# A change to a kernel

A Trainium2 kernel in raw Bass. Each change is traced through the code before it is run; then its result is given, and at the end why.

## The inputs

From the reference program:

~~~python
D_MODEL = 1024
BATCH = 1
SEQ = 1024
DEPTH = 1
DEC_BATCH = 8
DEC_SEQ = 4
PAST_LEN = 512
PAGE_SIZE = 128
N_META = 16
MIX_WIDTH = D_MODEL
POOL_WIDTH = MIX_WIDTH // 2
POOL_WINDOWS = (2, 4, 8, 16)
POOL_GROUP = POOL_WIDTH // len(POOL_WINDOWS)
POOL_HIST = max(POOL_WINDOWS) - 1
ATTN_WIDTH = MIX_WIDTH - POOL_WIDTH
HEAD_DIM = 64
N_HEADS = ATTN_WIDTH // HEAD_DIM
SB_BLOCK = 128
SB_BIAS_HI = -2.0
SB_BIAS_LO = -9.0
N_GROUPS = 4
EXPERTS_PER_GROUP = 8
N_EXPERTS = N_GROUPS * EXPERTS_PER_GROUP
TOP_K = 2
D_EXPERT = D_MODEL // 2
MOE_BLOCK = 64
EPS = 1e-6
kernel_name = 'hymba_pool_stickbreak_hmoe_step'
_drawn_inputs = setup_inputs
def setup_inputs(seed: int = 0) -> dict:
    key = jax.random.key(seed)
    ks = jax.random.split(key, 24)
    f32 = jnp.float32
    n_pages = PAST_LEN // PAGE_SIZE
    n_used = DEC_BATCH * n_pages
    n_phys = n_used + n_used // 4
    nrm = lambda k, shape, s: jax.random.normal(k, shape, f32) * s
    page_table = jax.random.permutation(ks[5], n_phys)[:n_used].reshape(DEC_BATCH, n_pages).astype(jnp.int32)
    sb_bias = jnp.broadcast_to(jnp.linspace(SB_BIAS_HI, SB_BIAS_LO, N_HEADS, dtype=f32), (DEPTH, N_HEADS)) + nrm(ks[20], (DEPTH, N_HEADS), 0.05)
    return {
        'x_prompt': nrm(ks[0], (BATCH, SEQ, D_MODEL), 1.0),
        'x_sample': nrm(ks[1], (DEC_BATCH, DEC_SEQ, D_MODEL), 1.0),
        'cache_k': nrm(ks[2], (DEPTH, n_phys, PAGE_SIZE, N_HEADS, HEAD_DIM), 1.0),
        'cache_v': nrm(ks[3], (DEPTH, n_phys, PAGE_SIZE, N_HEADS, HEAD_DIM), 1.0),
        'state_pool': nrm(ks[4], (DEPTH, DEC_BATCH, POOL_HIST, POOL_WIDTH), 1.0),
        'page_table': page_table,
        'meta_tokens': nrm(ks[6], (N_META, D_MODEL), 1.0),
        'norm_mix': 1.0 + nrm(ks[7], (DEPTH, D_MODEL), 0.02),
        'w_in': nrm(ks[8], (DEPTH, D_MODEL, POOL_WIDTH + 3 * ATTN_WIDTH), D_MODEL ** -0.5),
        'g_q': 1.0 + nrm(ks[9], (DEPTH, HEAD_DIM), 0.02),
        'g_k': 1.0 + nrm(ks[10], (DEPTH, HEAD_DIM), 0.02),
        'sb_bias': sb_bias,
        'w_pool': nrm(ks[11], (DEPTH, len(POOL_WINDOWS), POOL_GROUP, POOL_GROUP), POOL_GROUP ** -0.5),
        'pool_scale': 1.0 + nrm(ks[12], (DEPTH, POOL_WIDTH), 0.02),
        'w_out': nrm(ks[13], (DEPTH, MIX_WIDTH, D_MODEL), MIX_WIDTH ** -0.5),
        'norm_ffn': 1.0 + nrm(ks[14], (DEPTH, D_MODEL), 0.02),
        'w_group': nrm(ks[15], (DEPTH, D_MODEL, N_GROUPS), D_MODEL ** -0.5),
        'w_expert': nrm(ks[16], (DEPTH, D_MODEL, N_EXPERTS), D_MODEL ** -0.5),
        'w_gate': nrm(ks[17], (DEPTH, N_EXPERTS, D_MODEL, D_EXPERT), D_MODEL ** -0.5),
        'w_up': nrm(ks[18], (DEPTH, N_EXPERTS, D_MODEL, D_EXPERT), D_MODEL ** -0.5),
        'w_down': nrm(ks[19], (DEPTH, N_EXPERTS, D_EXPERT, D_MODEL), D_EXPERT ** -0.5),
    }
def setup_inputs(seed=0):
    import zlib
    import numpy as np
    out = dict(_drawn_inputs(seed))
    spreads = {}
    factors = {'g_q': 23.775, 'pool_scale': 2.938, 'norm_ffn': 3.341}
    for name, (base, spread) in spreads.items():
        noise = np.random.default_rng([zlib.crc32(name.encode()), seed]).standard_normal(out[name].shape)
        drawn = base * np.exp(spread * noise) if base else spread * noise
        out[name] = __import__('jax').numpy.asarray(drawn.astype(out[name].dtype))
    for name, factor in factors.items():
        out[name] = (out[name] * factor).astype(out[name].dtype)
    return out
~~~

## The kernel

This version passes the check below. Parts that the changes do not touch are left out, as marked.

~~~python
import math
import concourse.bass as bass
from concourse import mybir
F32 = mybir.dt.float32
F32R = mybir.dt.float32r
I32 = mybir.dt.int32
U32 = mybir.dt.uint32
ACT = mybir.ActivationFunctionType
ALU = mybir.AluOpType
AXX = mybir.AxisListType.X
P = 128
D = 1024
KT = D // P
SEQ, META = 1024, 16
TP = SEQ + META
DB, DS = 8, 4
TS = DB * DS
T = TP + TS
NT = -(-T // P)
ROWS = [min(P, T - P * t) for t in range(NT)]
LAST = NT - 1
TAILP = TP - P * LAST
H, HD = 8, 64
HP = H // 2
PW = 512
AW = H * HD
WINDOWS = (2, 4, 8, 16)
NG = len(WINDOWS)
HIST = 15
# ... lines 30 to 37 left out
PIECES = [(0, 512), (512, 512), (1024, T - 1024)]
UCOLS = -(-T // 3)
UPIECES = [(UCOLS * i, min(UCOLS, T - UCOLS * i)) for i in range(3)]
NE, NGRP, EPG = 32, 4, 8
F = D // 2
FT = F // P
CAP = 96
OVB = 2 * T // CAP
NBLK = NE + OVB
# ... lines 47 to 53 stand in the diff
assert BATCHES[-1][1] == NT
def row0(t):
    return P * t
class Chain:
    def __init__(self, eng, sem):
        self.eng, self.sem, self.n = eng, sem, 0
# ... lines 60 to 68 left out
def hybrid_step(nc, x_prompt, x_sample, cache_k, cache_v, state_pool, page_table, meta_tokens,
                norm_mix, w_in, g_q, g_k, sb_bias, w_pool, pool_scale, w_out, norm_ffn,
                w_group, w_expert, w_gate, w_up, w_down,
                y_all, k_all, v_all, pool_p, pool_s):
    base = 16512
    end = 229344
    def place(name, shape, dtype, at):
        size = 4
        for n in shape[1:]:
            size *= n
        size = -(-size // 32) * 32
        assert base <= at and at + size <= end, (name, at, size, end)
        return nc.alloc_sbuf_tensor_at(name, shape, dtype, offset=at), at + size
    at_x = base
    xh, at = place("xh", [P, KT, T], F32R, at_x)
    xl, at_w = place("xl", [P, KT, T], F32R, at)
# ... lines 85 to 97 left out
    qT, at = place("qT", [P, HP, T], F32, at_q)
    kT, at = place("kT", [P, HP, T], F32, at)
    junk, _ = place("junk", [P, D], F32, at_q)
    vv, at_m = place("vv", [P, NT, AW], F32, at)
    xt = []
    at = at_m
    for i in range(3):
        tns, at = place(f"xt{i}", [P, D], F32, at)
        xt.append(tns)
    gmix, at = place("gmix", [P, D], F32, at)
# ... lines 108 to 120 left out
    at_c = at
    wp_sb, at = place("wp_sb", [P, NG, P], F32, at_c)
    hist, at = place("hist", [P, PW], F32, at)
    up_rows, at = place("up_rows", [TAILP, PW], F32, at)
    us_rows, at = place("us_rows", [TS, PW], F32, at)
# ... lines 126 to 133 left out
    smp_mask, at = place("smp_mask", [P, DB // SQ, ROWS[-1]], F32, at)
# ... lines 135 to 140 left out
    pt_sb, at = place("pt_sb", [1, DB * NPG], I32, at)
    at_u = at
    u_ext, at = place("u_ext", [P, NG, 16 + TP], F32, at_m)
    es, at = place("es", [P, NG, DB, 20], F32, at)
    d_tail, at = place("d_tail", [P, NG, ROWS[-1]], F32, at)
    wsmall = []
    for i in range(2):
        tns, at = place(f"wsmall{i}", [P, DB, 20], F32, at)
        wsmall.append(tns)
    assert at <= at_c
    wsum, at = [], at_u
# ... lines 152 to 155 left out
    v_up = [place(f"v_up{i}", [P, AW], F32, at_u + 4 * AW * i)[0] for i in range(NVS)]
    unseen, at = place("unseen", [P, NK], F32, at_w)
    qz, at = place("qz", [P, HP, DB, 32], F32, at)
    dv_tail, at = place("dv_tail", [TAILP, AW], F32, at)
    o_sb, at = place("o_sb", [P, AW], F32, at)
# ... lines 161 to 178 left out
    at_k = [at_u, at_m + 512]
    pgk = [place(f"pgk{i}", [PAGE, SQ, NPG, P], F32, at_k[i])[0] for i in range(2)]
    pgv = [place("pgv0", [PAGE, SQ, AW], F32, at_m + 512 + slot)[0], vv[:, NPG:NPG + SQ, :]]
    assert at_m + 512 + 2 * slot <= at_m + 4 * NG * (16 + TP) and NARROW == P * NPG
    kTs = [x[:, :, NARROW:NARROW + PAST] for x in (qT, kT)]
    w_r, at = place("w_r", [P, KT, NGRP + NE], F32, at_u + 4 * D)
    lg, at_b = place("lg", [P, NT, NGRP + NE], F32, at)
    xmid, at_e = place("xmid", [P, NT, D], F32, at_q)
# ... lines 187 to 192 left out
    wo_lo = [place("wo_lo0", [P, KT, CG], F32R, at_u)[0]]
# ... lines 194 to 199 left out
    assert at_m + 512 + 2 * w_part <= at_c and at_e + 2 * w_part <= at_m + 512
    size = 4 * KT * F
# ... lines 202 to 204 left out
    w_ring = [place(f"w_ring{n}", [P, KT, F], F32, at)[0] for n, at in enumerate(at_ring)]
    assert 3 * size == 6 * 8 * KT * P
    assert at_w + 3 * size <= at_q and at_q + 3 * size <= at_e + size
    xg, xeT, yo = [], [], []
    at = at_e + size
    for i in range(2):
        tns, at = place(f"xg{i}", [P, D], F32, at)
        xg.append(tns)
    at_x2 = at
    for i in range(2):
        tns, at = place(f"xeT{i}", [P, KT, CAP], F32, at)
        xeT.append(tns)
    at_a = at
    assert at_a + 6400 <= at_ss
    at = at_c
# ... lines 220 to 226 stand in the diff
    gffn, at = place("gffn", [P, D], F32, at_u)
    nT = [place(f"nT{i}", [P, KT, P], F32, at_e + 4 * D * i)[0] for i in range(2)]
    junk2, at = place("junk2", [P, D], F32, at_e + 8 * D)
    assert at <= at_e + size
    def table(at, limit, shapes):
        found = []
        for nm, shape, dt in shapes:
            tns, at = place(nm, shape, dt, at)
            found.append(tns)
        assert at <= limit, (at, limit)
        return found
    row_oh, rhs, prod, tmp32, ek, le = table(at_x2, at_a, (
        ("row_oh", [P, 2, NB, CAP], F32), ("rhs", [P, 2, NB, 2 * NE], F32), ("prod", [P, 2, NB, NE], F32),
        ("tmp32", [P, NB, NE], F32), ("ek", [P, 2, NB, NE], F32), ("le", [P, NB, EPG], F32)))
    (before, ones, io_row, io4, io8, jt, tok, prow, gmx, goh, gex, gw, oh, mx, gt, rk, tr, rsum, eb, bsum) = table(at_a, at_ss, (
        ("before", [P, P], F32), ("ones", [P, P], F32), ("io_row", [P, P], F32), ("io4", [P, NGRP], F32),
        ("io8", [P, EPG], F32), ("jt", [P, OVMAX], F32), ("tok", [P, NT], F32), ("prow", [P, 1], F32), ("gmx", [P, NT], F32),
        ("goh", [P, NT, NGRP], F32), ("gex", [P, NT, NGRP], F32), ("gw", [P, NT], F32), ("oh", [P, 2, NT, EPG], F32),
        ("mx", [P, 2, NT], F32), ("gt", [P, 2, NT], F32), ("rk", [P, 2, NT], F32), ("tr", [P, 2, NT], F32),
        ("rsum", [P, NT], F32), ("eb", [P, NT, NE], F32), ("bsum", [P, NT, NE], F32)))
    (tab, gtab, nov, ovend, ovst, ovm, ovmi, gidx0, gidx1, sidx0, sidx1, gcol0, gcol1) = table(at_b, end, (
        ("tab", [CAP, NCOL], I32), ("gtab", [CAP, NCOL], F32),
        ("nov", [P, NE], F32), ("ovend", [P, NE], F32), ("ovst", [P, NE], F32), ("ovm", [1, 32], F32), ("ovmi", [1, 32], I32),
# ... lines 250 to 256 stand in the diff
        ("ov", [P, 2 * NT], F32), ("trw", [P, 2, NT], F32)))
    bank = nc.alloc_psum_tensor("bank", [P, 8, 512], F32)
    xT_ps = bank[:, 0:2, :].rearrange("p b (c n) -> p (b c) n", n=P)
# ... lines 260 to 301 left out
    NSG = DB // SQ
# ... lines 303 to 327 left out
    ring_at = {what: n for n, (what, _) in enumerate(ring)}
    def freed_by(n):
        eng = ring[n][1]
        return eng, len([1 for _, e in ring[:n + 1] if e == eng])
# ... lines 332 to 343 left out
    def sem(name):
        return nc.alloc_semaphore(name)
# ... lines 346 to 413 left out
    s_xr = [sem(f"residual_loaded{t}") for t in range(NT)]
    s_wo = sem("w_out_product")
# ... lines 416 to 422 stand in the diff
    s_n2 = sem("ffn_normed")
    s_n2T = sem("ffn_transposed")
# ... lines 425 to 428 left out
    s_yst = sem("residual_stored")
# ... lines 430 to 436 left out
    s_ovp = sem("overflow_tables_product")
    s_tab = sem("tables_ready")
# ... lines 439 to 445 stand in the diff
    s_xc = sem("block_right_copied")
    s_hT = sem("hidden_transposed")
    s_hl = sem("hidden_copied")
    s_gp = sem("gate_and_up_product")
# ... lines 450 to 457 stand in the diff
    s_pool = sem("pool_chain")
    order = [("v", 0), ("v", 1), ("k", 0), ("k", 1), ("q", 0), ("q", 1), ("u", 0), ("u", 1)]
    first_col = {"u": 0, "q": PW, "k": PW + AW, "v": PW + 2 * AW}
# ... lines 461 to 468 left out
    assert all(kind == "v" for kind, _, _ in steps[:NV])
# ... lines 470 to 478 left out
    tab_ps = bank[0:CAP, 7, 0:2 * NE]
    ov_ps = bank[0:CAP, 3, 0:2 * NOVC]
# ... lines 481 to 486 left out
    def logit_ps(t):
        return bank[:, 6, 0:NGRP + NE]
# ... lines 489 to 498 left out
        return 1 + i + 1 + 2 * ((i + 1) // 3)
    k_scr = nc.dram_tensor("k_scr", [DB, NPG, PAGE, AW], F32).ap()
# ... lines 501 to 507 stand in the diff
    w_out_v = w_out.rearrange("(kt p) e -> p kt e", p=P)
    LANE = 32
    LANES = CAP // LANE
    FA = F // 2
    DA = 3 * D // 4
    assert CAP == 3 * LANE
    def gate_ps(i):
        return bank[0:CAP, 2 + i, :]
    def up_left_ps(i):
        return bank[0:CAP, 4 + i, 0:FA]
    def up_right_ps(i, g):
        b, lo = ((2 + i, 0), (2 + i, FA), (4 + i, 0))[g]
        return bank[CAP:P, b, lo:lo + FA]
    y_left_ps = bank[0:CAP, 6, :]
    y_mid_ps = bank[0:CAP, 7, 0:DA - 512]
    def y_right_ps(g):
        b, lo = ((6, 0), (6, D - DA), (7, 0))[g]
        return bank[CAP:P, b, lo:lo + D - DA]
    def rows_of(g):
        return slice(LANE * g, LANE * g + LANE)
    hT_ps = bank[:, 0, 0:FT * CAP].rearrange("p (f n) -> p f n", f=FT)
    parts = []
    for b in range(NE + 1):
# ... lines 531 to 536 stand in the diff
    def weights_of(b, i, j):
        w = w_ring[slot_of(b, i, j)][:, :, :]
        return w if j < 2 else w.rearrange("p (f a) n -> p f (a n)", a=KT // FT)
    def loaded(b, i, j):
        turns = {len([c for c in range(3 * NE) if c % NWS == n]) for n in OVER[i]}
        assert type(b) is int or len(turns) == 1
        return 16 * (parts.index((b, j)) // NWS + 1) if type(b) is int else 8 * (b - i) + 16 * (max(turns) + 1 - NE // 2)
    def used(b, half):
        return 8 * b + 4 * half + 4
    def since(eng, sem, value):
        if not (type(value) is int and value <= 0):
            eng.wait_ge(sem, value)
    def blocks(eng, first, body, last, resume, further):
# ... lines 550 to 555 left out
        n_over = eng.value_load(ovmi[0:1, OVB:OVB + 1], min_val=0, max_val=OVB)
        with eng.If(n_over > 0):
            resume()
            with eng.Fori(0, OVB // 2) as i:
                for k in range(2):
                    with eng.If(n_over > 2 * i + k):
                        further(k, 2 * i + k + NE)
    blk = nc.Block()
    with nc.allow_non_contiguous_dma(reason="small vectors and broadcasts"), blk as block:
        @block.sync
        def _(sp):
# ... lines 567 to 586 left out
            def copy_page(n):
                src, dst = ((cache_k, k_scr), (cache_v, v_scr))[n // (DB * NPG)]
                b, j = n // NPG % DB, n % NPG
                page = sp.value_load(pt_sb[0:1, b * NPG + j:b * NPG + j + 1], min_val=0, max_val=cache_k.shape[0] - 1)
                sp.dma_start(dst[b, j].rearrange("(a p) d -> a p d", a=1),
                             src[bass.ds(page, 1), :, :, :].rearrange("a p h d -> a p (h d)")).then_inc(s_cp, 16)
            def load_v_up(t):
# ... lines 594 to 596 left out
                if t == 0:
                    sp.dma_start(dst[1:P, :], v_all[0:P - 1, :]).then_inc(loaded, 16)
                elif t < LAST:
                    sp.dma_start(dst[:, :], v_all[P * t - 1:P * t + P - 1, :]).then_inc(loaded, 16)
                else:
                    sp.dma_start(dst[0:TAILP, :], v_all[P * t - 1:TP - 1, :]).then_inc(loaded, 16)
            load_x(0)
            sp.dma_start(gmix[:, :], norm_mix.to_broadcast([P, D])).then_inc(s_const, 16)
# ... lines 605 to 613 left out
            for s in range(NS):
# ... lines 615 to 633 left out
                if s == NV:
                    sp.dma_start(hist[0:DB * HIST, :], state_pool.rearrange("b h w -> (b h) w")).then_inc(s_hld, 16)
# ... lines 636 to 646 left out
                if s >= NV:
                    while pages < min(2 * DB * NPG, 2 * (s - NV + 1)):
# ... lines 649 to 651 left out
            sp.dma_start(pool_p, up_rows[TAILP - HIST:TAILP, :]).then_inc(s_ust, 16)
            sp.dma_start(u_scr, us_rows[:, :]).then_inc(s_uscr, 16)
            sp.dma_start(pool_s[:, 0:HIST - DS, :], state_pool[:, DS:HIST, :]).then_inc(s_ust, 16)
            sp.wait_ge(s_cp, 16 * 2 * DB * NPG)
# ... lines 656 to 669 left out
            sp.dma_start(pool_s[:, HIST - DS:HIST, :],
# ... lines 671 to 710 left out
            sp.dma_start(gffn[:, :], norm_ffn.to_broadcast([P, D])).then_inc(s_wr, 16)
            sp.dma_start(w_r[:, :, 0:NGRP], w_group.rearrange("(p kt) e -> p kt e", p=P)).then_inc(s_wr, 16)
            sp.dma_start(w_r[:, :, NGRP:NGRP + NE], w_expert.rearrange("(p kt) e -> p kt e", p=P)).then_inc(s_wr, 16)
            def load_half(j, e, b, i, half):
                part = (gate_v, up_v, down_v)[j][slice(e, e + 1) if type(e) is int else bass.ds(e, 1)].rearrange("a p k f -> (a p) k f")
                dst = weights_of(b, i, j)
                h = dst.shape[1] // 2
                k = slice(h * half, h * half + h)
                sp.dma_start(dst[:, k, :], part[:, k, :]).then_inc(s_wl[slot_of(b, i, j)][half], 16)
            def load_part(q):
# ... lines 721 to 727 stand in the diff
                    sp.wait_ge(s_dp if j == 2 else s_gp, used(b, half))
            def load_pair(q):
                for half in range(2):
# ... lines 731 to 737 stand in the diff
                    for j in range(2):
                        load_half(j, e, b, i, half)
# ... lines 740 to 748 stand in the diff
                    sp.wait_ge(s_wo, len(wsteps))
                    load_part(5)
                sp.wait_ge(s_n2, t + 1)
                sp.dma_start(n_scr[row0(t):row0(t) + r, :], xg[t % 2][0:r, :]).then_inc(s_nst[t % 2], 16)
                sp.dma_start(y_all[row0(t):row0(t) + r, :], xmid[0:r, t, :]).then_inc(s_yst, 16)
                if t in (1, 3, 5):
# ... lines 755 to 765 stand in the diff
            load_part(9)
            q = NWS
            while q < len(parts):
# ... lines 769 to 776 left out
            n_over = sp.value_load(ovmi[0:1, OVB:OVB + 1], min_val=0, max_val=OVB)
            with sp.If(n_over > 0):
                with sp.Fori(0, OVB // 2) as i:
                    for k in range(2):
                        with sp.If(n_over > 2 * i + k):
                            e = sp.value_load(ovmi[0:1, bass.ds(2 * i + k, 1)], min_val=0, max_val=NE - 1)
# ... lines 783 to 786 left out
            sp.wait_ge(s_sc, 16 * NE)
        @block.gpsimd
        def _(pool):
# ... lines 790 to 828 left out
            def diff(g):
# ... lines 830 to 835 left out
                while n < w:
                    dst, dsts = wsum[k % 2], wsmall[k % 2]
                    chain.done(pool.tensor_tensor(dst[:, 2 * n - 1:16 + TP], src[:, 2 * n - 1:16 + TP],
                                                  src[:, n - 1:16 + TP - n], ALU.add))
                    chain.done(pool.tensor_tensor(dsts[:, :, 2 * n - 1 + 1:20], srcs[:, :, 2 * n - 1 + 1:20],
                                                  srcs[:, :, n:20 - n], ALU.add))
# ... lines 842 to 853 left out
                pool.tensor_tensor(u[:, 0:lo], sums[:, 0:lo], u[:, 0:lo], ALU.subtract).then_inc(s_d, 1)
                pool.wait_ge(s_d, g + 1)
            for g in range(NG):
# ... lines 857 to 864 stand in the diff
                                          base=0, pattern=[[1, P]], channel_multiplier=-1))
            for out, pattern, first, mult in ((tok[:, :], [[P, NT]], -T, 1), (io4[:, :], [[1, NGRP]], -NGRP, 0),
                                              (io8[:, :], [[1, EPG]], -EPG, 0), (io_row[:, :], [[1, P]], 0, 0),
                                              (jt[:, :], [[CAP, OVMAX]], CAP, 0)):
                chain.link(pool.iota(out, pattern, base=first, channel_multiplier=mult,
                                     allow_small_or_imprecise_dtypes=True))
# ... lines 871 to 877 stand in the diff
                if b >= 2:
                    pool.wait_ge(s_xt, b - 1)
# ... lines 880 to 908 stand in the diff
            with pool.If(n_over > 0):
                for b in range(3):
# ... lines 911 to 922 stand in the diff
            def square(t):
                r = ROWS[t]
# ... lines 925 to 931 left out
            def norm_stages(i):
                if 1 <= i <= NT:
                    t, r = i - 1, ROWS[i - 1]
                    act.wait_ge(s_xT, t + 1)
                    act.activation(xh[:, :, row0(t):row0(t) + r], xT_ps[:, :, 0:r], ACT.Copy).then_inc(s_xh, 1)
# ... lines 937 to 944 left out
            def split_hi(n):
# ... lines 946 to 948 left out
                act.activation(w_hi[n % 2][:, :, :], w_raw[n % 2][:, :, :], ACT.Copy).then_inc(s_whi, 1)
# ... lines 950 to 953 left out
            for s in range(NS + 4):
# ... lines 955 to 959 left out
                if s < NV:
                    _, half, t = steps[s]
                    r = ROWS[t]
                    act.wait_ge(s_pr, s + 1)
                    act.activation(vv[0:r, t, half * CG:half * CG + CG], proj_ps(s)[0:r, :], ACT.Copy).then_inc(s_v, 1)
# ... lines 965 to 978 left out
                if 4 <= m < NQK + 4:
# ... lines 980 to 983 left out
                    act.activation(dst[:, 2 * half:2 * half + 2, row0(t):row0(t) + r],
                                   head_ps(m - 4)[:, :, 0:r], ACT.Copy).then_inc(s_ke, 1)
# ... lines 986 to 1006 left out
            act.activation(es[:, :, :, 1:16],
                           bank[:, 6, 0:NG * DB * HIST].rearrange("p (g b i) -> p g b i", g=NG, b=DB),
                           ACT.Copy).then_inc(s_uc, 1)
            for i, (g, piece) in enumerate(usteps):
# ... lines 1011 to 1015 left out
                if piece < 2:
                    act.activation(u_ext[:, g, 16 + lo:16 + lo + n], ps[:, 0:n], ACT.Copy).then_inc(s_uc, 1)
                else:
                    act.activation(u_ext[:, g, 16 + lo:16 + TP], ps[:, 0:TP - lo], ACT.Copy).then_inc(s_uc, 1)
                    act.activation(es[:, g, :, 16:20], ps[:, TP - lo:T - lo].rearrange("p (b j) -> p b j", j=DS),
                                   ACT.Copy).then_inc(s_uc, 1)
                    act.activation(us_cols[:, g, :], ps[:, TP - lo:T - lo], ACT.Copy).then_inc(s_uc, 1)
# ... lines 1023 to 1026 left out
            act.activation(up_rows[:, :], bank[0:TAILP, 6, :], ACT.Copy).then_inc(s_ur, 1)
            act.activation(us_rows[:, :], bank[0:TS, 7, :], ACT.Copy).then_inc(s_ur, 1)
# ... lines 1029 to 1040 left out
            def copy_keys(k, j):
# ... lines 1042 to 1045 left out
                act.activation(kTs[k % 2][:, j, :], bank[:, 4 + n % 2, :], ACT.Copy).then_inc(s_te, 1)
            def copy_sample_weights(g):
                for j in range(2):
# ... lines 1049 to 1052 left out
                    if j == 0:
                        act.activation(smp_wT[:, 0:NPG, :], t_ps(n), ACT.Copy).then_inc(s_te, 1)
                    else:
                        act.activation(smp_wT[0:ROWS[-1], NPG, :], t_ps(n)[0:ROWS[-1], 0, :], ACT.Copy).then_inc(s_te, 1)
            def copy_sample_o(g):
# ... lines 1058 to 1060 left out
                act.activation(o_sb[:, :], o_smp_ps, ACT.Copy).then_inc(s_os, 1)
# ... lines 1062 to 1096 left out
            def hi_o(t):
# ... lines 1098 to 1100 left out
                act.activation(cat_tile(HI, t)[:, HP:KT, 0:r], o_ps(t)[:, :, 0:r], ACT.Copy).then_inc(s_oh, 1)
            def split_out_hi(n):
# ... lines 1103 to 1108 left out
                act.activation(wo_hi[n][:, :, :], wo_raw[n][:, :, :], ACT.Copy).then_inc(s_woh, 1)
            for i in range(NU + 3):
# ... lines 1111 to 1134 left out
                if pool_slot(i) is not None:
# ... lines 1136 to 1149 left out
            for t in range(NT + 1):
                if t >= 1:
# ... lines 1152 to 1155 left out
                    act.activation(nT[i % 2][:, :, 0:r], norm_ps(i)[:, :, 0:r], ACT.Copy).then_inc(s_n2c, 1)
# ... lines 1157 to 1169 left out
            def block_left(b, i):
                act.wait_ge(s_xt, b + 1)
                since(act, s_gp, 8 * b - 8)
                act.activation(xeT[i][:, 0:KT // 2, :], xT_ps[:, 0:KT // 2, 0:CAP], ACT.Copy).then_inc(s_xe, 1)
            def silu(b, i):
                act.wait_ge(s_gp, 8 * b + 8)
                since(act, s_h, b)
                act.activation(sgl[:, :], gate_ps(i), ACT.Silu).then_inc(s_si, 1)
            def copy_hidden(b):
# ... lines 1179 to 1191 stand in the diff
                silu(0, 0)
            def block_act(i, b):
# ... lines 1194 to 1212 stand in the diff
        def _(dve):
            chain = Chain(dve, s_dve)
            def mean_square(t):
                c = slice(t % 2, t % 2 + 1)
                dve.wait_ge(s_ssq, t + 1)
                dve.tensor_scalar(ss[0:ROWS[t], c], ss[0:ROWS[t], c], 1.0 / D, EPS, ALU.mult, ALU.add).then_inc(s_ms, 1)
# ... lines 1219 to 1258 left out
            for s in range(NS + 1):
# ... lines 1260 to 1265 left out
                if 0 <= m < NQK:
                    r = ROWS[steps[s][2]]
                    dve.wait_ge(s_sq, m + 1)
                    chain.link(dve.reduce_sum(hs[0:r, m % 2, :], sq[m % 2][0:r, :].rearrange("p (h d) -> p h d", d=HD),
                                              axis=AXX))
                    dve.tensor_scalar(hs[0:r, m % 2, :], hs[0:r, m % 2, :], 1.0 / HD, EPS,
                                      ALU.mult, ALU.add).then_inc(s_hms, 1)
# ... lines 1273 to 1287 left out
            for g in range(NSG):
                chain.link(dve.tensor_scalar(pflt[:, 3:4], pflt[:, 1:2], float(DS), float(TAILP + DS * SQ * g), ALU.mult, ALU.add))
                chain.link(dve.tensor_tensor(pflt[:, 4:5], pflt[:, 3:4], pflt[:, 0:1], ALU.add))
# ... lines 1291 to 1293 left out
                chain.link(dve.tensor_scalar(smp_mask[:, g, :], smp_mask[:, g, :], -1.0, 1.0, ALU.mult, ALU.add))
# ... lines 1295 to 1413 left out
            def mark(q):
# ... lines 1415 to 1421 left out
                dve.tensor_tensor(gex[:, ts, :], lg[:, ts, 0:NGRP], wide(gmx[:, ts], NGRP), ALU.subtract).then_inc(s_gx, 1)
# ... lines 1423 to 1436 left out
                for t in range(lo, min(hi, LAST)):
# ... lines 1438 to 1440 left out
                    else:
                        last = dve.tensor_tensor(bsum[:, t + 1, :], bsum[:, t, :], eb[:, t, :], ALU.add)
                last.then_inc(s_eb, 1)
            def place_slots(q):
# ... lines 1445 to 1447 left out
                chain.link(dve.reduce_sum(gw[:, ts], gex[:, ts, :], axis=AXX))
                chain.link(dve.reciprocal(gw[:, ts], gw[:, ts]))
                chain.link(dve.tensor_scalar(gt[:, 0, ts], gt[:, 1, ts], 1.0, None, ALU.add))
# ... lines 1451 to 1460 left out
                chain.link(dve.reduce_sum(rk[:, :, ts], prod[:, :, 0:n, :], axis=AXX))
                rows = tok[:, ts].rearrange("p (x t) -> p x t", x=1).to_broadcast([P, 2, n])
                chain.done(dve.tensor_tensor(tr[:, :, ts], rows, rk[:, :, ts], ALU.subtract))
                slots = io_row[:, 0:CAP].rearrange("p (x y s) -> p x y s", x=1, y=1).to_broadcast([P, 2, n, CAP])
                chain.done(dve.tensor_tensor(row_oh[:, :, 0:n, :], slots, each(rk[:, :, ts], CAP), ALU.is_equal))
# ... lines 1466 to 1468 left out
            def norm_scale(t):
                r = ROWS[t]
                c = slice(t % 2, t % 2 + 1)
                if t == 0:
                    dve.wait_ge(s_wr, 48)
                    dve.wait_ge(s_zr, 1)
                dve.wait_ge(s_ssq2, t + 1)
                dve.tensor_scalar(ss[0:r, c], ss[0:r, c], 1.0 / D, EPS, ALU.mult, ALU.add).then_inc(s_ms2, 1)
# ... lines 1477 to 1487 left out
            for s, (n, t) in enumerate(wsteps):
# ... lines 1489 to 1496 left out
                dve.tensor_tensor(dst, out_ps(s)[0:r, :], dst, ALU.add).then_inc(s_xm, 1)
# ... lines 1498 to 1509 left out
            dve.tensor_scalar(tab[:, 0:NE], tab_ps[:, 0:NE], prow[0:CAP, :], None, ALU.add).then_inc(s_ix, 1)
            chain.link(dve.tensor_copy(gtab[:, 0:NE], tab_ps[:, NE:2 * NE]))
            chain.link(dve.tensor_tensor(cmp_[:, :, :], wide(count_ps, OVMAX), over(jt[:, :], NE), ALU.is_gt))
            chain.link(dve.reduce_sum(nov[:, :], cmp_[:, :, :], axis=AXX))
            chain.link(dve.tensor_tensor_scan(ovend[:, :], nov[:, :], nov[:, :], 0.0, ALU.add, ALU.bypass))
            chain.link(dve.tensor_tensor(ovst[:, :], ovend[:, :], nov[:, :], ALU.subtract))
            chain.link(dve.tensor_copy(ovm[0:1, OVB:OVB + 1], ovend[0:1, NE - 1:NE]))
            ends_ = ovend[0:1, :].rearrange("p (x e) -> p x e", x=1).to_broadcast([1, OVB, NE])
            blocks_ = io_row[0:1, 0:OVB].rearrange("p (o x) -> p o x", x=1).to_broadcast([1, OVB, NE])
            chain.link(dve.tensor_tensor(past[:, :, :], ends_, blocks_, ALU.is_le))
            chain.link(dve.reduce_sum(ovm[0:1, 0:OVB], past[:, :, :], axis=AXX))
            chain.link(dve.tensor_scalar(ovm[0:1, 0:OVB], ovm[0:1, 0:OVB], float(NE - 1), None, ALU.min))
            dve.tensor_copy(ovmi[0:1, 0:OVB + 1], ovm[0:1, 0:OVB + 1]).then_inc(s_tab, 1)
            def name_gather(b, i):
                dve.wait_ge(s_gl[i], 16 * (b // 2) if type(b) is int else 8 * (b - i))
# ... lines 1525 to 1531 stand in the diff
                since(dve, s_gp, 8 * b - 8)
# ... lines 1533 to 1539 stand in the diff
                    gates = gcol[i][:, 0:1]
                dve.wait_ge(s_gp, 8 * b + 8)
                dve.wait_ge(s_si, b + 1)
                since(dve, s_hT, b)
                def by_row(ap, rows, lo):
                    return ap[rows, lo:lo + FA].rearrange("t (p f) -> t p f", f=FT)
                wide_out = hid[:, :].rearrange("t (f p) -> t p f", f=FT)
                half = FA // FT
                dve.scalar_tensor_tensor(out=wide_out[:, 0:half, :], in0=by_row(sgl, slice(0, CAP), 0), scalar=gates,
                                         in1=up_left_ps(i).rearrange("t (p f) -> t p f", f=FT),
                                         op0=ALU.mult, op1=ALU.mult)
                for g in range(LANES):
                    rows = rows_of(g)
                    last = dve.scalar_tensor_tensor(out=wide_out[rows, half:P, :], in0=by_row(sgl, rows, FA),
                                                    scalar=gates[rows, :],
# ... lines 1555 to 1565 stand in the diff
                hidden(0, 0)
# ... lines 1567 to 1577 stand in the diff
                for k in range(2):
                    chain.done(dve.tensor_tensor(ek_ov[:, k, :, :].rearrange("p t (g e) -> p t g e", g=NGRP),
                                                 by_expert(oh[:, k, :, :]), by_group(goh[:, :, :]), ALU.mult))
# ... lines 1581 to 1583 left out
                chain.done(dve.reduce_sum(ov[:, :], mine, axis=AXX))
                chain.link(dve.tensor_tensor(cmp_ov[:, :, :], wide(all_(rk[:, :, :]), OVMAX), over(jt[:, :], 2 * NT), ALU.is_ge))
                chain.link(dve.reduce_sum(bk[:, :], cmp_ov[:, :, :], axis=AXX))
                chain.link(dve.scalar_tensor_tensor(out=all_(rw[:, :, :]), in0=bk[:, :], scalar=-float(CAP), in1=all_(rk[:, :, :]),
                                                    op0=ALU.mult, op1=ALU.add))
                rows = tok[:, :].rearrange("p (x t) -> p x t", x=1).to_broadcast([P, 2, NT])
                chain.done(dve.tensor_tensor(trw[:, :, :], rows, rw[:, :, :], ALU.subtract))
                chain.link(dve.tensor_tensor(ov[:, :], ov[:, :], bk[:, :], ALU.add))
                chain.link(dve.tensor_scalar(bk[:, :], bk[:, :], 0.0, None, ALU.is_gt))
                chain.link(dve.tensor_tensor(ov[:, :], ov[:, :], bk[:, :], ALU.mult))
                chain.link(dve.tensor_scalar(ov[:, :], ov[:, :], -1.0, None, ALU.add))
                chain.done(dve.tensor_tensor(row_ov[:, :, :], over(io_row[:, 0:CAP], 2 * NT), wide(all_(rw[:, :, :]), CAP), ALU.is_equal))
# ... lines 1596 to 1600 left out
                chain.done(dve.tensor_scalar(tab[:, NE:NCOL], ov_ps[:, 0:NOVC], prow[0:CAP, :], None, ALU.add))
                chain.link(dve.tensor_copy(gtab[:, NE:NCOL], ov_ps[:, NOVC:2 * NOVC]))
                for b in range(NE, NE + 3):
                    name_gather(b, b % 2)
                for b in range(NE, NE + 2):
                    block_right(b, b % 2)
            def further_dve(i, b):
# ... lines 1608 to 1614 stand in the diff
        def _(pe):
            def transpose_x(t):
                r = ROWS[t]
# ... lines 1618 to 1665 left out
            def transpose_history():
                pe.wait_ge(s_hld, 16)
                pe.wait_ge(s_ke, NQK)
                n = DB * HIST
# ... lines 1670 to 1964 left out
            def transpose_block(b, i, gathered):
                pe.wait_ge(s_gl[i], gathered)
                if not (type(b) is int and b == 0):
                    pe.wait_ge(s_xe, b)
                    pe.wait_ge(s_xc, b)
                for k in range(KT):
                    last = pe.transpose(xT_ps[:, k, 0:CAP], xg[i][0:CAP, k * P:(k + 1) * P], ident[0:CAP, 0:CAP])
                last.then_inc(s_xt, 1)
            def turns(b, i):
                return 16 * (b // 2 + 1) if type(b) is int else 8 * (b - i) + 16
            def gate_up_product(b, i, half):
                w = [weights_of(b, i, j) for j in range(2)]
                if half == 0:
                    pe.wait_ge(s_xe, b + 1)
                    pe.wait_ge(s_xc, b + 1)
                    since(pe, s_h, b - 1)
                for j in range(2):
                    pe.wait_ge(s_wl[slot_of(b, i, j)][half], loaded(b, i, j))
                for k in range(KT // 2 * half, KT // 2 * (half + 1)):
                    first, ends = k == 0, k == KT - 1
                    def right(g):
                        return pe.matmul(up_right_ps(i, g), xeT[i][:, k, rows_of(g)], w[1][:, k, FA:F],
                                         start=first and g != 1, stop=ends, skip_group_check=True)
                    for g in range(LANES):
                        pe.matmul(gate_ps(i)[rows_of(g), :], xeT[i][:, k, rows_of(g)], w[0][:, k, :],
# ... lines 1990 to 1992 left out
                    lasts = [pe.matmul(up_left_ps(i)[rows_of(g), :], xeT[i][:, k, rows_of(g)], w[1][:, k, 0:FA],
                                       start=first, stop=ends, skip_group_check=True) for g in range(LANES)]
# ... lines 1995 to 1997 left out
            def transpose_hidden(b):
                pe.wait_ge(s_h, b + 1)
                since(pe, s_hl, b)
                pe.wait_ge(s_xe, min(b + 2, NE) if type(b) is int else b + 2)
                for ft in range(FT):
                    last = pe.transpose(hT_ps[:, ft, :], hid[:, ft * P:(ft + 1) * P], ident[0:CAP, 0:CAP])
                last.then_inc(s_hT, 1)
# ... lines 2005 to 2011 stand in the diff
                        pe.wait_ge(s_wl[slot_of(b, i, 2)][ft // 2], loaded(b, i, 2))
                    first, ends = ft == 0, ft == FT - 1
                    def right(g):
                        return pe.matmul(y_right_ps(g), hT[:, ft, rows_of(g)], w[:, ft, DA:D],
                                         start=first and g != 1, stop=ends, skip_group_check=True)
                    for g in range(LANES):
                        pe.matmul(y_left_ps[rows_of(g), :], hT[:, ft, rows_of(g)], w[:, ft, 0:512],
# ... lines 2019 to 2021 left out
                    lasts = [pe.matmul(y_mid_ps[rows_of(g), :], hT[:, ft, rows_of(g)], w[:, ft, 512:DA],
                                       start=first, stop=ends, skip_group_check=True) for g in range(LANES)]
                    lasts.append(right(2))
                    if ft % 2 == 1:
                        for last in lasts:
                            last.then_inc(s_dp, 1)
# ... lines 2028 to 2057 left out
            def further_pe(i, b):
                for half in range(2):
                    gate_up_product(b, i, half)
                transpose_hidden(b)
# ... lines 2062 to 2068 stand in the diff
    import numpy as np
    import concourse.bacc as bacc
    from concourse.bass_utils import run_bass_kernel_spmd
    nc = bacc.Bacc("TRN2", target_bir_lowering=False, num_devices=1)
    arrays, args = {}, {}
    for name, value in inputs.items():
        a = np.ascontiguousarray(value)
        arrays[f"in_{name}"] = a
        ap = nc.dram_tensor(f"in_{name}", a.shape, mybir.dt.from_np(a.dtype), kind="ExternalInput").ap()
        args[name] = ap[0] if name in _LAYERED else ap
    for name, shape in _OUTS.items():
        args[name] = nc.dram_tensor(f"out_{name}", shape, F32, kind="ExternalOutput").ap()
# ... lines 2081 to 2083 left out
    return (y[META:TP].reshape(1, SEQ, D), y[TP:T].reshape(DB, DS, D),
            k[:TP].reshape(1, 1, TP, H, HD), v[:TP].reshape(1, 1, TP, H, HD), r["out_pool_p"].reshape(1, 1, HIST, PW),
            k[TP:].reshape(1, DB, DS, H, HD), v[TP:].reshape(1, DB, DS, H, HD),
            r["out_pool_s"].reshape(1, DB, HIST, PW))
~~~

## The check

Each version is built for the chip and then run in the instruction-level simulator with its race detector on. The run must end, and the outputs must be finite and agree with the reference within bounds. A version can fail by a data race, a semaphore race, a deadlock, NaN or inf, wrong values, a read of memory that it has not written, or a refusal by the build. The simulator fills memory that was never written with NaN and refuses most reads of bytes that still belong to an earlier tile. The race detector takes semaphore waits and drains, with what follows from them, as order. Queue order serves between TensorE's matmuls and transposes, except in the row-tile case below; on another engine it does not order a compute instruction's write after an earlier compute instruction's read, whatever the distance. It also counts as data races, when nothing orders them, two engines on one PSUM bank and 32-partition quadrant, reads included; two matmuls from different row tiles of one tiling mode into one bank and quadrant; and two Pool instructions in which different Q7 cores both read or both write the same 16 partitions, the cores being counted from each operand's start partition. A wait on an engine's compute instruction covers its earlier compute instructions. Most reads of SBUF or PSUM bytes last written under another tensor's name are refused, padding included.

## Change 1, to the kernel above

~~~diff
--- before.py
+++ after.py
@@ -47,7 +47,6 @@
 NOVC = OVB + 3
 NCOL = NE + NOVC
 OVMAX = -(-T // CAP) - 1
-NY = T + CAP
 NCONST = 3
 BATCHES = [(3 * i, 3 * i + 3) for i in range(3)]
 NB = 3
@@ -220,7 +219,6 @@
     for i in range(2):
         tns, at = place(f"yo{i}", [CAP, D], F32, at)
         yo.append(tns)
-    zrow, _ = place("zrow", [CAP, D], F32, at_c)
     hT, at = place("hT", [P, FT, CAP], F32, at_u)
     sgl, at = place("sgl", [CAP, F], F32, at)
     hid, at = place("hid", [CAP, F], F32, at)
@@ -250,7 +248,7 @@
         ("gidx0", [CAP, 1], I32), ("gidx1", [CAP, 1], I32), ("sidx0", [CAP, 1], I32), ("sidx1", [CAP, 1], I32),
         ("gcol0", [CAP, 1], F32), ("gcol1", [CAP, 1], F32)))
     gidx, sidx, gcol = (gidx0, gidx1), (sidx0, sidx1), (gcol0, gcol1)
-    cmp_, past = table(at_c, at_c + 8 * D, (("cmp", [P, NE, OVMAX], F32), ("past", [1, OVB, NE], F32)))
+    cmp_, past = table(at_u, at_u + 4 * (FT * CAP + 2 * F), (("cmp", [P, NE, OVMAX], F32), ("past", [1, OVB, NE], F32)))
     (row_ov, rhs_ov, col_ov, ek_ov, cmp_ov, bk, rw, ov, trw) = table(at_ring[-1], at_ring[-1] + size, (
         ("row_ov", [P, 2 * NT, CAP], F32), ("rhs_ov", [P, 2 * NT, 2 * NOVC], F32), ("col_ov", [P, 2 * NT, NOVC], F32),
         ("ek_ov", [P, 2, NT, NE], F32), ("cmp_ov", [P, 2 * NT, OVMAX], F32), ("bk", [P, 2 * NT], F32), ("rw", [P, 2, NT], F32),
@@ -416,7 +414,7 @@
     s_xm = sem("residual_added")
     s_wr = sem("router_weights_loaded")
     s_tbl = sem("router_tables_ready")
-    s_zr = sem("zero_rows_ready")
+    s_zr = sem("zero_logits_and_rows_ready")
     s_ssq2 = sem("sumsq2_ready")
     s_ms2 = sem("meansq2_ready")
     s_rms2 = sem("rms2_ready")
@@ -439,7 +437,8 @@
     s_wl = [[sem(f"w_ring{n}_loaded{half}") for half in range(2)] for n in range(NWS)]
     s_ix = sem("gather_rows_named")
     s_gc = sem("block_gates_ready")
-    s_sx2 = sem("scatter_rows_named")
+    s_sx2 = sem("sum_rows_named")
+    s_ga = [sem(f"sums_gathered{i}") for i in range(2)]
     s_gl = [sem(f"gathered{i}") for i in range(2)]
     s_xt = sem("block_transposed")
     s_xe = sem("block_left_copied")
@@ -450,8 +449,7 @@
     s_si = sem("silu_ready")
     s_h = sem("hidden_ready")
     s_dp = sem("down_product")
-    s_ya = sem("left_rows_copied")
-    s_yd = sem("right_rows_copied")
+    s_yd = sem("rows_added")
     s_sc = sem("block_scattered")
     s_dve = sem("dve_chain")
     s_act = sem("act_chain")
@@ -501,7 +499,7 @@
     v_scr = nc.dram_tensor("v_scr", [DB, NPG, PAGE, AW], F32).ap()
     u_scr = nc.dram_tensor("u_scr", [TS, PW], F32).ap()
     w_in_v = w_in.rearrange("(kt p) e -> p kt e", p=P)
-    n_scr = nc.dram_tensor("n_scr", [NY, D], F32).ap()
+    n_scr = nc.dram_tensor("n_scr", [T, D], F32).ap()
     gate_v = w_gate.rearrange("e (p kt) f -> e p kt f", p=P)
     up_v = w_up.rearrange("e (p kt) f -> e p kt f", p=P)
     down_v = w_down.rearrange("e (p ft) d -> e p ft d", p=P)
@@ -531,6 +529,10 @@
         parts += [(b, 0), (b, 1)] if b < NE else []
         parts += [(b - 1, 2)] if b >= 1 else []
     OVER = ((6, 7, 8), (2, 3, 5))
+    def expert_of(b):
+        return EPG * (b % NGRP) + b // NGRP
+    def column_of(b):
+        return expert_of(b) if b < NE else b
     assert not {parts.index((NE - 1, j)) % NWS for j in range(3)} & set(OVER[0])
     def slot_of(b, i, j):
         return parts.index((b, j)) % NWS if type(b) is int else OVER[i][j]
@@ -721,7 +723,7 @@
                 b, j = parts[q]
                 for half in range(2):
                     free_part(q, half)
-                    load_half(j, b, b, b % 2, half)
+                    load_half(j, expert_of(b), b, b % 2, half)
             def free_part(q, half):
                 if q >= NWS:
                     b, j = parts[q - NWS]
@@ -731,7 +733,7 @@
                     for p in (q, q + 1):
                         b, j = parts[p]
                         free_part(p, half)
-                        load_half(j, b, b, b % 2, half)
+                        load_half(j, expert_of(b), b, b % 2, half)
             def load_further(e, b, i):
                 sp.wait_ge(s_gp, 8 * b - 8)
                 for half in range(2):
@@ -740,9 +742,6 @@
                 sp.wait_ge(s_dp, 8 * b - 8)
                 for half in range(2):
                     load_half(2, e, b, i, half)
-            sp.wait_ge(s_zr, 2)
-            sp.dma_start(n_scr[T:NY, :], zrow[:, :]).then_inc(s_yst, 16)
-            sp.dma_start(y_all[T:NY, :], zrow[:, :]).then_inc(s_yst, 16)
             for t in range(NT):
                 r = ROWS[t]
                 if t == LAST:
@@ -755,11 +754,11 @@
                     sp.wait_ge(s_wo, tile_done(t))
                     load_part({1: 0, 3: 1, 5: 3}[t])
                 if t in (3, 7):
-                    sp.wait_ge(s_yst, 16 * (2 + t + 1))
+                    sp.wait_ge(s_yst, 16 * (t + 1))
                     load_part({3: 2, 7: 4}[t])
             for q in (6, 7, 8):
                 load_part(q)
-            sp.wait_ge(s_yst, 16 * (NT + 2))
+            sp.wait_ge(s_yst, 16 * NT)
             sp.wait_ge(s_lgp, NT)
             for i in range(2):
                 sp.wait_ge(s_gl[i], 16)
@@ -857,8 +856,8 @@
                 diff(g)
             pool.wait_ge(s_wo, NT)
             pool.memset(lg[:, LAST, :], 0.0).then_inc(s_zr, 1)
-            pool.memset(zrow[:, :], 0.0).then_inc(s_zr, 1)
-            pool.wait_ge(s_zr, 2)
+            for i in range(2):
+                pool.memset(yo[i][:, :], 0.0).then_inc(s_zr, 1)
             chain.link(pool.memset(ones[:, :], 1.0))
             chain.link(pool.memset(before[:, :], 1.0))
             chain.link(pool.affine_select(out=before[:, :], in_=before[:, :], compare_op=ALU.is_gt, fill=0.0,
@@ -871,7 +870,7 @@
             pool.iota(prow[:, :], [[0, 1]], base=T, channel_multiplier=1,
                       allow_small_or_imprecise_dtypes=True).then_inc(s_tbl, 1)
             def rows_named(b, further):
-                return (tab[:, b:b + 1] if b < NE else further[b % 2][:, 0:1]).bitcast(U32)
+                return (tab[:, column_of(b):column_of(b) + 1] if b < NE else further[b % 2][:, 0:1]).bitcast(U32)
             def gather(b):
                 i = b % 2
                 pool.wait_ge(s_ix, 1 if b < NE else b - NE + 2)
@@ -880,29 +879,33 @@
                 pool.indirect_dma_start(out=xg[i][0:CAP, :], out_offset=None, in_=n_scr,
                                         in_offset=bass.IndirectOffsetOnAxis(ap=rows_named(b, gidx), axis=0),
                                         bounds_check=T - 1, oob_is_err=False).then_inc(s_gl[i], 16)
-            def scatter(b):
-                pool.wait_ge(s_ya, b + 1)
-                pool.wait_ge(s_yd, b + 1)
+            def gather_sums(b):
+                i = b % 2
+                pool.wait_ge(s_sc, 16 * (b - 1)) if b >= 2 else pool.wait_ge(s_zr, 3)
                 if b >= NE:
                     pool.wait_ge(s_sx2, b - NE + 1)
+                pool.indirect_dma_start(out=yo[i][:, :], out_offset=None, in_=y_all,
+                                        in_offset=bass.IndirectOffsetOnAxis(ap=rows_named(b, sidx), axis=0),
+                                        bounds_check=T - 1, oob_is_err=False).then_inc(s_ga[i], 16)
+            def scatter(b):
+                pool.wait_ge(s_yd, b + 1)
                 pool.indirect_dma_start(out=y_all,
                                         out_offset=bass.IndirectOffsetOnAxis(ap=rows_named(b, sidx), axis=0),
-                                        in_=yo[b % 2][:, :], in_offset=None, compute_op=ALU.add,
-                                        bounds_check=NY - 1).then_inc(s_sc, 16)
-            def moved(b):
-                if b < NE - 3 or b >= NE:
-                    pool.wait_ge(s_gl[(b + 3) % 2], 16 * ((b + 3) // 2 + 1))
-                pool.wait_ge(s_sc, 16 * (b + 1))
+                                        in_=yo[b % 2][:, :], in_offset=None,
+                                        bounds_check=T - 1, oob_is_err=False).then_inc(s_sc, 16)
             for i in range(2):
                 pool.wait_ge(s_nst[i], 16 * len(range(i, NT, 2)))
-            pool.wait_ge(s_yst, 16 * (NT + 2))
-            for b in range(3):
+            pool.wait_ge(s_yst, 16 * NT)
+            for b in range(2):
+                gather(b)
+            gather_sums(0)
+            for b in range(2, 4):
                 gather(b)
             for b in range(NE - 1):
-                if b + 3 < NE:
-                    gather(b + 3)
+                gather_sums(b + 1)
                 scatter(b)
-                moved(b)
+                if b + 4 < NE:
+                    gather(b + 4)
             pool.wait_ge(s_tab, 1)
             n_over = pool.value_load(ovmi[0:1, OVB:OVB + 1], min_val=0, max_val=OVB)
             scatter(NE - 1)
@@ -911,12 +914,14 @@
                     gather(NE + b)
                 for i in range(2):
                     pool.wait_ge(s_gl[(NE + i) % 2], 16 * ((NE + i) // 2 + 1))
-                pool.wait_ge(s_sc, 16 * NE)
                 for o in range(OVB):
                     with pool.If(n_over > o):
+                        pool.wait_ge(s_sc, 16 * (NE + o))
+                        gather_sums(NE + o)
                         gather(NE + o + 3)
                         scatter(NE + o)
-                        moved(NE + o)
+                        pool.wait_ge(s_gl[(NE + o + 3) % 2], 16 * ((NE + o + 3) // 2 + 1))
+                        pool.wait_ge(s_sc, 16 * (NE + o + 1))
         @block.scalar
         def _(act):
             chain = Chain(act, s_act)
@@ -1179,13 +1184,6 @@
                 act.wait_ge(s_hT, b + 1)
                 since(act, s_dp, 8 * b)
                 act.activation(hT[:, :, :], hT_ps, ACT.Copy).then_inc(s_hl, 1)
-            def left_rows(b, i):
-                act.wait_ge(s_dp, 8 * b + 8)
-                since(act, s_sc, 16 * b - 16)
-                act.activation(yo[i][:, 0:512], y_left_ps, ACT.Copy)
-                for g in range(2):
-                    last = act.activation(yo[i][rows_of(g), DA:D], y_right_ps(g), ACT.Copy)
-                last.then_inc(s_ya, 1)
             def first_act():
                 for b in range(2):
                     block_left(b, b)
@@ -1194,19 +1192,16 @@
                 copy_hidden(b)
                 silu(b + 1, 1 - i)
                 block_left(b + 2, i)
-                left_rows(b, i)
             def last_act(b):
                 copy_hidden(b)
                 if b == NE - 2:
                     silu(b + 1, 1)
-                left_rows(b, b % 2)
             def resume_act():
                 for b in range(NE, NE + 2):
                     block_left(b, b % 2)
             def further_act(i, b):
                 silu(b, i)
                 copy_hidden(b)
-                left_rows(b, i)
                 block_left(b + 2, i)
             blocks(act, first_act, block_act, last_act, resume_act, further_act)
         @block.vector
@@ -1525,7 +1520,7 @@
                 dve.tensor_copy(gidx[i][:, :], tab[:, bass.ds(b, 1)]).then_inc(s_ix, 1)
             def name_scatter(b, i):
                 dve.wait_ge(s_sc, 16 * b - 16)
-                dve.wait_ge(s_ya, b - 1)
+                dve.wait_ge(s_yd, b - 1)
                 dve.tensor_copy(sidx[i][:, :], tab[:, bass.ds(b, 1)]).then_inc(s_sx2, 1)
             def block_right(b, i):
                 dve.wait_ge(s_xt, b + 1)
@@ -1533,7 +1528,7 @@
                 dve.tensor_copy(xeT[i][:, KT // 2:KT, :], xT_ps[:, KT // 2:KT, 0:CAP]).then_inc(s_xc, 1)
             def hidden(b, i):
                 if type(b) is int:
-                    gates = gtab[:, b:b + 1]
+                    gates = gtab[:, column_of(b):column_of(b) + 1]
                 else:
                     dve.tensor_copy(gcol[i][:, :], gtab[:, bass.ds(b, 1)]).then_inc(s_gc, 1)
                     dve.wait_ge(s_gc, b - NE + 1)
@@ -1555,11 +1550,15 @@
                                                     in1=up_right_ps(i, g).rearrange("t (p f) -> t p f", f=FT),
                                                     op0=ALU.mult, op1=ALU.mult)
                 last.then_inc(s_h, 1)
-            def right_rows(b, i):
+            def add_rows(b, i):
                 dve.wait_ge(s_dp, 8 * b + 8)
-                since(dve, s_sc, 16 * b - 16)
-                dve.tensor_copy(yo[i][:, 512:DA], y_mid_ps)
-                dve.tensor_copy(yo[i][rows_of(2), DA:D], y_right_ps(2)).then_inc(s_yd, 1)
+                dve.wait_ge(s_ga[i], 16 * (b // 2 + 1) if type(b) is int else 8 * (b - i) + 16)
+                dve.tensor_tensor(yo[i][:, 0:512], y_left_ps, yo[i][:, 0:512], ALU.add)
+                dve.tensor_tensor(yo[i][:, 512:DA], y_mid_ps, yo[i][:, 512:DA], ALU.add)
+                for g in range(LANES):
+                    rows = rows_of(g)
+                    last = dve.tensor_tensor(yo[i][rows, DA:D], y_right_ps(g), yo[i][rows, DA:D], ALU.add)
+                last.then_inc(s_yd, 1)
             def first_dve():
                 for b in range(2):
                     block_right(b, b)
@@ -1567,11 +1566,11 @@
             def block_dve(i, b):
                 hidden(b + 1, 1 - i)
                 block_right(b + 2, i)
-                right_rows(b, i)
+                add_rows(b, i)
             def last_dve(b):
                 if b == NE - 2:
                     hidden(b + 1, 1)
-                right_rows(b, b % 2)
+                add_rows(b, b % 2)
             def resume_dve():
                 def all_(ap):
                     return ap.rearrange("p k t -> p (k t)")
@@ -1608,7 +1607,7 @@
                 hidden(b, i)
                 name_gather(b + 3, 1 - i)
                 name_scatter(b, i)
-                right_rows(b, i)
+                add_rows(b, i)
                 block_right(b + 2, i)
             blocks(dve, first_dve, block_dve, last_dve, resume_dve, further_dve)
         @block.tensor
@@ -2005,7 +2004,6 @@
             def down_product(b, i):
                 w = weights_of(b, i, 2)
                 pe.wait_ge(s_hl, b + 1)
-                since(pe, s_ya, b)
                 since(pe, s_yd, b)
                 for ft in range(FT):
                     if ft % 2 == 0:
@@ -2062,7 +2060,7 @@
                 down_product(b, i)
                 transpose_block(b + 2, i, turns(b, i) + 16)
             blocks(pe, first_pe, block_pe, last_pe, resume_pe, further_pe)
-_OUTS = {"y_all": (NY, D), "k_all": (T, AW), "v_all": (T, AW), "pool_p": (HIST, PW), "pool_s": (DB, HIST, PW)}
+_OUTS = {"y_all": (T, D), "k_all": (T, AW), "v_all": (T, AW), "pool_p": (HIST, PW), "pool_s": (DB, HIST, PW)}
 _LAYERED = ("cache_k", "cache_v", "state_pool", "w_in", "w_pool", "w_out", "w_group", "w_expert", "w_gate", "w_up",
             "w_down")
 def kernel(**inputs):
~~~

### Trace

1. The diff, hunk by hunk.
- `NY` and `zrow` go; `n_scr` and `y_all` shrink to T = 1072 rows.
- `cmp_`/`past` move from `at_c` to `at_u`.
- `s_zr` now counts three memsets: `lg`, `yo[0]`, `yo[1]`.
- `s_ga[2]` is added and `s_ya` goes; `s_yd` means all rows added.
- `expert_of`/`column_of` permute the blocks; weight loads, table columns and gates use them.
- SP loses `wait_ge(s_zr, 2)` and two zero stores; its `s_yst` counts drop by 2.
- Pool: `gather_sums` is new, `scatter` no longer accumulates, and `moved` and its waits go from the main loop.
- ACT loses `left_rows`. DVE's `right_rows` becomes `add_rows` over banks 6 and 7. PE loses `since(pe, s_ya, b)`.

2. Space for the moved tables. OVMAX = ceil(1072/96) − 1 = 11 and OVB = 2144 // 96 = 22. `cmp` takes 32·11·4 = 1408 B and `past` 22·32·4 = 2816 B, in all 4224. The limit is 4·(4·96 + 2·512) = 5632 B, so `assert at <= limit` holds.

3. Do the moved tables overwrite something live? `gffn` fills `at_u` to +4096 and `w_r` follows, so `past` covers the first 128 B of `w_r`. DVE writes `cmp_` after `tab_ps` and `count_ps`, which PE computes from one-hots made from the logits. All logit products, and the norms that fed them, therefore come before. The exact waits (lines 1498 to 1509) are left out, but the table product needs the last tile's logits.

4. Do later tenants hit the tables too early? `past` spans offsets 1408 to 4224, meeting `hT` (0 to 1536), `sgl` (1536 to 3584) and `hid` (3584 to 5632). ACT writes `sgl` in `silu(0)` after `wait_ge(s_gp, 8)`. PE's `gate_up_product(0)` waits `s_xc >= 1`, raised by `block_right(0)`, which DVE issues after reading `past`. `hT` follows `s_hT`, which follows `s_h`. `hid` is DVE's own write, and the `past` reduction is a `chain.link`. The chain through `s_xc` closes ACT's side.

5. The memsets of `yo`. `yo[0]` is the old `zrow` place. `yo[1]` covers `at_c`+4096 to +8192, which earlier held `up_rows` and `us_rows` (2048 B each). Can their output DMAs still be reading? Pool first does `wait_ge(s_wo, NT)`. `us_rows` goes to `u_scr` under `s_uscr`, and `up_rows` to `pool_p` under `s_ust`. SP's waits on them (lines 656 to 669 and 671 to 710) are left out, as is the place of the second `wo_lo` (194 to 199). No printed line shows a conflict; this stays a residual risk.

6. Does `s_zr` stay sound? DVE waits 1 for `lg`, the first of three increments, all by Pool in order. `gather_sums(0)` and `(1)` wait 3. All three start at partition 0, so each core keeps its own partitions. SP's lost wait is replaced where it matters: SP's first action in the tile loop waits `s_n2`, which DVE raises after its own `s_zr` wait, and part loads keep their `s_wo` waits.

7. Row names. `prow` is T + slot and `tok` is row − T, so a filled slot gives its row and an empty slot gives T + slot ≥ T. With `bounds_check=T - 1, oob_is_err=False`, empty slots move nothing in either direction. Their `yo` rows hold memset zeros or earlier finite values, so `add_rows` reads only written bytes.

8. Lost updates, the core of the change. The Trainium skill's DMA page says nothing orders DMAs except a completion semaphore. Hand run:
- b=0: `gather_sums(1)`, then `scatter(0)` after `s_yd >= 1`, then `gather(4)`.
- b=1: `gather_sums(2)` waits `s_sc >= 16`, then `scatter(1)`.
- b=15: `gather_sums(16)` waits 240 (scatters 0 to 14), then `scatter(15)`.
- b=30: `gather_sums(31)` waits 480, `scatter(30)`; then `scatter(31)`.

So `gather_sums(b+1)` may overlap `scatter(b)` in `y_all`. Can they share a row? `expert_of(b) = 8*(b%4) + b//4`: neighbours lie in different groups. `ek` is the product of `oh` (two picks within a group) and `goh` (one group), so a token's two experts share a group and their blocks are at least 4 apart. The rows are disjoint, and a true second visit waits on the earlier scatter.

9. `scatter(30)` and `scatter(31)` may be in flight together. Groups 2 and 3 differ, so rows differ. Is `s_sc` ambiguous? Outside overflow the remaining wait is SP's 16·32, which needs both. In overflow, DVE's `name_scatter(32)` waits 496 on it as well. Mean load is 2144/32 = 67 with spread near 8, so an expert above 96 is unlikely for these near-isotropic inputs and that branch is probably not taken.

10. Reuse of `yo` and `s_ga`. `gather_sums(b)` waits for scatters up to b−2, the previous owner of `yo[b%2]`. `add_rows(b)` waits `16 * (b // 2 + 1)`: 16 at b=0, 128 at b=15, 256 at b=31. The next increment on the same semaphore comes only after `scatter(b)`, so no mixture occurs.

11. Is there a deadlock from moving `gather`? `gather(b+4)` waits `s_xt >= b+3` after `scatter(b)`. DVE does `block_right(b+2)`, which waits `s_xt >= b+3`, before `add_rows(b)`, so that value is already there. `gather(3)` needs block 1 transposed, which of the gathers needs only 0 and 1, besides the first copies and block 0's first weight loads. `gather_sums(b)` is issued before the scatter that depends on it.

12. Legality of `add_rows`. Each `tensor_tensor` has one PSUM input and one SBUF input, within the PSUM page's limit of one. The two-SBUF quadrant hazard does not arise, although `y_right_ps(g)` starts at partition 96. Widths are 512, 256 and 256 and writes are disjoint. PE waits `since(pe, s_yd, b)`, covering the earlier adds by DVE, so banks 6 and 7 are free. ACT's dropped reads leave no `s_ya` waiter; `name_scatter` now uses `s_yd`.

13. Weights and counts. `load_part` and `load_pair` use `expert_of(b)`, and gates and rows use `column_of(b)`. Overflow columns keep b. SP waits `16 * (t + 1)` right after t+1 stores; Pool waits `16 * NT` before any sums read. Outputs slice only up to T.

14. Weighing. No certain fault appears on the printed lines. The riskiest access is `gather_sums(b+1)` beside `scatter(b)` in `y_all`; the `expert_of` permutation closes it, provided the detector judges actual rows. Lesser risks are `yo[1]` over `up_rows` and an overflow run. A pass is the forecast.

Verdict before the run: it passes the check (chance of passing: 73 in 100).

### Result

The version passed the check. It also gave the right result on a Trainium2 chip.

## Why change 1 passed

A near version failed with a data race:

~~~text
RaceCondition: Single-core race (core 0)
WRITE(yo0_147) without proper synchronization with prior op WRITE(cmp_195) which is DVE instruction #571, but this WRITE is only synchronized with DVE instructions through #569. The current op is SDMA packets on SWDGE queue 0 (qPoolDynamic) engines 0,1,2,3,4,5,6,7,8,9,10,11,12,13,14,15 (#2 on engine 0).
Prior Instruction I-5582 : DVE TensorTensor wait:S[dve_chain]>=284 out=[dt.float32@cmp_195_set:[[352, 128], [1, 352]]] in=[dt.float32@bank_set+1632:[[4096, 128], [1, 32], [0, 11]], dt.float32@jt_167_set:[[11, 128], [0, 32], [1, 11]]] op=AluOpType.is_gt  update:S[dve_chain]++1
[cut]
~~~

From that version to this one:

~~~diff
--- before.py
+++ after.py
@@ -249,5 +249,5 @@
         ("gcol0", [CAP, 1], F32), ("gcol1", [CAP, 1], F32)))
     gidx, sidx, gcol = (gidx0, gidx1), (sidx0, sidx1), (gcol0, gcol1)
-    cmp_, past = table(at_c, at_c + 8 * D, (("cmp", [P, NE, OVMAX], F32), ("past", [1, OVB, NE], F32)))
+    cmp_, past = table(at_u, at_u + 4 * (FT * CAP + 2 * F), (("cmp", [P, NE, OVMAX], F32), ("past", [1, OVB, NE], F32)))
     (row_ov, rhs_ov, col_ov, ek_ov, cmp_ov, bk, rw, ov, trw) = table(at_ring[-1], at_ring[-1] + size, (
         ("row_ov", [P, 2 * NT, CAP], F32), ("rhs_ov", [P, 2 * NT, 2 * NOVC], F32), ("col_ov", [P, 2 * NT, NOVC], F32),
~~~

The weak place is the start of `yo[0]`, which lies at `at_c`. `gather_sums(0)` writes it by DMA early, right after `gather(0)` and `gather(1)`. Those waited for `s_ix` at 1, raised by the DVE write of `tab[:, 0:NE]`. `gather_sums(0)` itself adds only `pool.wait_ge(s_zr, 3)`. DVE writes `cmp_` after that `s_ix` increment, behind the `gtab` copy, and Pool waits for nothing later than that increment before this DMA; its `s_tab` wait comes only after the main loop.

The near version kept `cmp_` and `past` at `at_c`. Its message names `WRITE(yo0_147)` from the SWDGE queue against `WRITE(cmp_195)`, DVE instruction #571, with synchronization only through #569. Instruction #569 is likely the `s_ix` write, with the `gtab` copy between. Before the change, `yo` was written only after `s_dp`, far behind the tables.

`table(at_u, at_u + 4 * (FT * CAP + 2 * F), ...)` moves both tables onto `hT`, `sgl` and `hid`. ACT writes `sgl` only after `s_gp`, and `hT` only after `s_hT`; both follow `block_right(0)`, whose `s_xc` increment follows the table reads on DVE. DVE's own `hid` write is behind `chain.link`. The rule is the check's: waits give order between engines.

The trace in hindsight. The forecast was right. Step 4 decided it, closing the new place through `s_xc`; steps 3 and 4 never say why the tables moved. Step 5 calls `yo[0]` "the old `zrow` place" and omits that `cmp_` stood there too, the pair that raced in the near run. Step 7 is right that a filled slot gives its row, but its "so" leaves out a term: T + slot plus row − T is row + slot, and the printed `tr` also subtracts `rk`, giving row. The other numbers recount.

Step 3 leaned on the left-out table waits, step 5 on left-out DMA waits, step 9 on a guessed load. The pass settles the first two for the simulated run. Whether overflow ran is not shown.

To carry over. When a buffer gains an earlier writer, such as a DMA that preloads sums, list every tensor placed on its bytes and check that the new writer waits for their last access, not merely for an earlier instruction on that engine.
